# A change to a kernel

A Trainium2 kernel in raw Bass. Each change is traced through the code before it is run; then its result is given, and at the end why.

## The inputs

From the reference program:

~~~python
D_MODEL = 1024
BATCH = 1
SEQ = 256
DEPTH = 2
GRID_W = 64
CTX_LEN = 256
N_MIXERS = 2
GLA_HEADS = 4
GLA_DK = D_MODEL // 2
GLA_DV = D_MODEL
GLA_DK_HEAD = GLA_DK // GLA_HEADS
GLA_DV_HEAD = GLA_DV // GLA_HEADS
GLA_LOW_RANK = 16
GLA_GATE_NORM = 16.0
GLA_CHUNK = 64
ROPE_BASE = 10000.0
NA_HEADS = 16
NA_HEAD_DIM = D_MODEL // NA_HEADS
NA_KH = 8
NA_KW = 16
D_FF = 2816
CONV_W = 3
EPS = 1e-6
DEPTH_2 = 1
N_META = 16
D_MIX = D_MODEL
D_HYENA = D_MIX // 2
D_HGRN = D_MIX - D_HYENA
HYENA_ORDER = 2
SHORT_CONV = 3
FILTER_EMB = 33
FILTER_BANDS = (FILTER_EMB - 1) // 2
FILTER_HIDDEN = 64
DECAY_TARGET = 1e-2
FAST_DECAY_PCT = 0.3
SLOW_DECAY_PCT = 1.5
HGRN_HEAD_DIM = 128
HGRN_HEADS = D_HGRN // HGRN_HEAD_DIM
CHUNK = 64
N_GROUPS = 8
EXPERTS_PER_GROUP = 8
N_EXPERTS = N_GROUPS * EXPERTS_PER_GROUP
TOP_K = 2
D_EXPERT = D_MODEL // 2
MOE_BLOCK = 128
D_HYENA_PROJ = (HYENA_ORDER + 1) * D_HYENA
D_HGRN_PROJ = 5 * D_HGRN
D_IN_PROJ = D_HYENA_PROJ + D_HGRN_PROJ
def setup_inputs(seed=0):
    out = dict(first_inputs(seed))
    for name, value in second_inputs(seed + 1).items():
        if name != "x":
            out[name + "_2"] = value
    return out
def setup_inputs(seed=0):
    import zlib
    import numpy as np
    out = dict(_drawn_inputs(seed))
    spreads = {}
    factors = {'norm1_g': 3.395,
     'norm2_g': 3.411,
     'ffn_conv_b': 3.646,
     'gla_a_b': 3.18,
     'gla_norm_g': 5.121,
     'na_rpb': 7.567,
     'conv_b_2': 2.674,
     'filt_freq_2': 6.135,
     'hyena_norm_2': 5.34,
     'lb_fwd_2': 8.0,
     'lb_bwd_2': 8.0,
     'hgrn_norm_2': 6.954,
     'norm_mix_2': 3.166,
     'norm_ffn_2': 4.088,
     'norm_final_2': 5.642}
    for name, (base, spread) in spreads.items():
        noise = np.random.default_rng([zlib.crc32(name.encode()), seed]).standard_normal(out[name].shape)
        drawn = base * np.exp(spread * noise) if base else spread * noise
        out[name] = __import__('jax').numpy.asarray(drawn.astype(out[name].dtype))
    for name, factor in factors.items():
        out[name] = (out[name] * factor).astype(out[name].dtype)
    return out
~~~

## The kernel

This version passes the check below. Parts that the changes do not touch are left out, as marked.

~~~python
from contextlib import ExitStack
import numpy as np
import concourse.bass as bass
from concourse import mybir
F32 = mybir.dt.float32
F32R = mybir.dt.float32r
I32 = mybir.dt.int32
U32 = mybir.dt.uint32
ALU = mybir.AluOpType
ACT = mybir.ActivationFunctionType
AX_X = mybir.AxisListType.X
P = 128
D = 1024
DC = D // P
# ... lines 15 to 17 left out
FC = D_FF // P
# ... lines 19 to 29 left out
NE, NG, EPG = 64, 8, 8
DE = 512
# ... lines 32 to 35 left out
GE = P // 32
NGRP = NE // GE
EXTRA = (2 * NT - 1) // WIN
MIDDLE = NGRP // 2
# ... lines 40 to 44 left out
LOG_EXP = "natural_log_exp_and_others"
# ... lines 46 to 65 left out
KR_N = 8 + NE + P
# ... lines 67 to 70 left out
def first_block_slabs():
    out = []
    def add(kind, layer, index, kc, w, free, slot, after=None):
# ... lines 74 to 84 left out
    turn = [0]
# ... lines 86 to 103 left out
def build(nc, d, out):
    ctx = ExitStack()
    with ctx:
# ... lines 107 to 116 left out
        S = Sems()
        pb = [ctx.enter_context(nc.psum_tensor(f"bank{i}", [P, 512], F32)) for i in range(8)]
# ... lines 119 to 128 left out
        eps = sb("eps", [P, 1])
# ... lines 130 to 154 left out
        ident = ka[:, 0:128]
# ... lines 156 to 250 left out
        r_lg, r_t1, r_t2 = t(2, NG + NE), t(2, NE), t(2, NE)
        r_sm, r_oh, r_M = t(20, 2), t(6, 16), t(3, 2, NE)
        r_cnt, r_key, r_gate, r_kg, r_kx = t(7, NE), t(2, 2), t(2, 2), t(2, 2), t(2, 2)
# ... lines 254 to 256 left out
        z_tok, r_h2 = t(2, D), t(2, D)
        e_xw, y_at = t(2, DC, P), t.at[0]
        y_g = t(2, D)
        r_S, r_Sg, r_SgT = t(2, 2, P), t(2, 2, P), t(2, 2 * P)
        e_sg, e_hid, e_hT = t(2, 256), t(2, 256), t(2, P)
        n_acc, n_rstd = t(2, 4), t(2, 2)
# ... lines 263 to 265 left out
        kr, wr, gains, late_free = t(KR_N), t(DC, NG + NE), t(2, D), t(512)
# ... lines 267 to 271 left out
        for n, (_, _, _, kc, w, f, s, after) in enumerate(slabs):
# ... lines 273 to 288 left out
            return FIRST["ada"] + g if g < ADA_EARLY else FIRST["ada_late"] + g - ADA_EARLY
        spec_slab, out2_slab = FIRST["in2"] + 6, FIRST["out2"]
        spec_ring, out2_ring = [slot_of[spec_slab + i] for i in range(2)], [slot_of[out2_slab + i] for i in range(2)]
        spec = [ring[r][:, 0:6 * HY].rearrange("p (a b) -> p a b", b=HY) for r in spec_ring]
        hy_tmp = ring[spec_ring[0]][:, 6 * HY:8 * HY].rearrange("p (a b) -> p a b", b=HY)
        f_hs, f_hd = [ring[r][:, 0:6 * HY].rearrange("p (o a b) -> p o a b", o=2, b=HY) for r in out2_ring]
        e_slot = [arena[:, slot_at[0]:slot_at[0] + 4096], arena[:, slot_at[1]:slot_at[1] + 4096], ring[spec_ring[0]][:, :], hflat,
                  ring[spec_ring[1]][:, :], xflat, ring[out2_ring[0]][:, :], ring[out2_ring[1]][:, :]]
        ones_flat = ones[:, :, :].rearrange("p a b -> p (a b)")
        NINTH = NSLOT
# ... lines 299 to 308 stand in the diff
        GLA_AHEAD = 5
        g_scan = kg[:, KG["scan"][0]:KG["scan"][0] + TT]
        G_ORDER = [[4, 5, 6, 7, 0, 1, 2, 3], [7, 6, 5, 4, 3, 2, 1, 0]]
        def g_u(i, c):
            return pb[2 + c % 2][:, 256 * (i % 4 // 2):256 * (i % 4 // 2) + 256]
        def block32(x, late):
            return x.rearrange("p (c n) -> p c n", n=CH)[:, :, CH // 2 * late:CH // 2 * late + CH // 2]
        A_CONV = 2 * FC
        H_TILES = [(N_META, 128), (N_META + 128, 128), (0, N_META)]
# ... lines 318 to 329 left out
        def norm_plan(name, chunks):
            norms[name] = (seen[0], seen[1])
            seen[0] += chunks
# ... lines 333 to 341 left out
        def _(sp):
            sp.dma_start(xT[:, :, :], d["xT"].rearrange("p (c t) -> p c t", t=TT)).then_inc(S["xT_in"], 16)
            for n in range(len(slabs)):
                if free[n]:
                    sp.wait_ge(S[free[n][0]], free[n][1])
                if n == out2_slab:
                    sp.wait_ge(S["spec_mm"], 10)
                kc, w = slabs[n][3:5]
                sp.dma_start(place[n], d["slabs"][n, :, 0:kc * w].rearrange("p (c n) -> p c n", n=w)).then_inc(S[landed[n][0]], 16)
            weights = (d["w_gate_2"], d["w_up_2"], d["w_down_2"])
            def load(n):
                if n == NINTH:
                    sp.wait_ge(S["hyena_y"], HC)
                    sp.wait_ge(S["n_act"], 4)
                    for i, home in enumerate(ninth):
                        if i == 6:
                            sp.wait_ge(S["h2_tr"], 5)
                        sp.dma_start(home, weights[n % 3][n // 3, :, 512 * i:512 * i + 512]).then_inc(S["xT_in"], 16)
                    return
                s, use = slot_and_use(n)
                if n < NSLOT:
                    sp.wait_ge(S[first_free[n][0]], first_free[n][1])
# ... lines 364 to 369 stand in the diff
            sp.wait_ge(S["tables"], 1)
            table = r_tab.bitcast(I32)
            n_extra = sp.value_load(table[0:1, EXTRA:EXTRA + 1], min_val=0, max_val=EXTRA)
            with sp.Fori(0, EXTRA) as j:
                with sp.If(j < n_extra):
                    e = sp.value_load(table[0:1, bass.ds(j, 1)], min_val=0, max_val=NE - 1)
                    sp.wait_ge(S["gu_mm"], GE * MIDDLE)
                    sp.wait_ge(S["down_mm"], GE * MIDDLE)
                    sp.wait_ge(S["x_done"], j + 1)
                    for part in range(3):
                        v = weights[part][bass.ds(e, 1), :, :].rearrange("o p n -> p (o n)")
                        sp.dma_start(e_slot[part], v).then_inc(S["x_in"], 16)
            sp.wait_ge(S["x_done"], n_extra + 1)
            for n in range(3 * GE * MIDDLE, 3 * NE):
                load(n)
            sp.wait_ge(S["out_set"], 1)
            sp.dma_start(out[0:P, :], r_h2[:, 0, :]).then_inc(S["stored"], 16)
            sp.wait_ge(S["stored"], 32)
        @block.gpsimd
        def _(pool):
# ... lines 390 to 393 left out
            pool.memset(eps[:, :], EPS).then_inc(S["ones_set"], 1)
            for hd in range(8):
                h, p = hd // 2, hd % 2
                for i, (x, y) in enumerate(((g_e3[:, two(h, p), :], g_qk[:, h, :]), (g_tm[:, p, :], g_qk[:, 4 + h, :]))):
# ... lines 398 to 455 left out
            pool.dma_start(gains, d["k_gains"]).then_inc(S["route_in"], 16)
        @block.tensor
        def _(pe):
# ... lines 459 to 462 left out
            def norm_chunk(name, c, chunks, bank, T, n):
# ... lines 464 to 467 left out
                mm(pb[bank][:, 0:T], ON[n], sq[:, (q0 + c) % 2, 0:T], start=c == 0, stop=c == chunks - 1).then_inc(S["sq_used"], 1)
# ... lines 469 to 529 left out
            def ada_products(g, bank, o):
                w = got(ada_slab(g))
                for c in range(DC):
                    for j in range(4):
                        last = mm(bank[32 * j:32 * j + 32, o:o + P], ada_sc[:, c, :], w[:, c, P * j:P * j + P], start=c == 0, stop=c == DC - 1,
                                  skip_group_check=True)
# ... lines 536 to 540 left out
            def ada_turn(g):
# ... lines 542 to 544 left out
                pe.transpose(pb[2 + g % 2][:, 0:P], ada_rows_sb[:, g % 2, :], ident).then_inc(S["ada_tr"], 1)
# ... lines 546 to 647 left out
            def scan_out(h):
# ... lines 649 to 652 left out
                for tt in range(4):
                    bank, o = pb[6 + tt // 2], 256 * (tt % 2)
# ... lines 655 to 687 left out
            for m in range(GLA_AHEAD):
                w = got(FIRST["gla_out"] + m // 4)
                for k in range(6):
                    mm(pb[m][:, :], w[:, k, 128 * (m % 4):128 * (m % 4) + 128], g_qk[:, 4 * (k % 2) + k // 2, :], start=k == 0, stop=False,
                       skip_group_check=True)
# ... lines 693 to 697 left out
            for m in range(DC):
# ... lines 699 to 701 left out
                for k in range(6 if m < GLA_AHEAD else 0, DC):
                    last = mm(pb[m % GLA_AHEAD][:, :], w[:, k, 128 * (m % 4):128 * (m % 4) + 128], g_qk[:, 4 * (k % 2) + k // 2, :], start=k == 0, stop=k == DC - 1,
                              skip_group_check=True)
# ... lines 705 to 747 left out
            def na_out(j):
# ... lines 749 to 758 left out
                for a in range(2):
                    last = mm(pb[j % 2][64 * a:64 * a + 64, 128:256], n_rs[:, (2 * j + a) % 6, 1:2].to_broadcast([P, 64]), ident, start=True, stop=True,
                              skip_group_check=True)
# ... lines 762 to 874 left out
            def head_out(h):
                tb, tm, tg, e2, e3, qe3 = q_set[h % 2]
                bank = pb[6 + h % 2]
# ... lines 878 to 881 left out
                for tt in range(2):
# ... lines 883 to 886 left out
                    for i, (c, dr, st) in enumerate(terms):
                        r0 = CH * (c % 2)
                        last = mm(bank[r0:r0 + CH, o:o + P], qe3[:, dr, CH * c:CH * c + CH], q_S[:, st, :], start=False, stop=i == len(terms) - 1,
                                  skip_group_check=True)
# ... lines 891 to 905 left out
            def spectrum(g):
                od, i = g // 5, g % 5
                bank = pb[g % 2]
# ... lines 909 to 912 left out
                for a, kt in enumerate(order):
                    r = 32 * (g % 4) if i < 4 else 0
                    rows = slice(r, r + 32) if kt == 2 else slice(0, P)
                    if i < 4:
                        last = mm(bank[:, :], dft_w(i, kt, r0=r), (f_hs if i < 2 else f_hd)[rows, od, kt, :], start=a == 0, stop=a == 2,
                                  skip_group_check=True)
# ... lines 919 to 966 left out
            for od in range(2):
                turn_b, dft_b, inv_b = HY_BANKS[od]
                for c in range(HC):
# ... lines 970 to 975 left out
                    for r in range(4):
                        last = mm(pb[turn_b[2]][32 * r:32 * r + 32, 128 * c:128 * c + 128], hy_u[:, c, LATE_T:T2], ident, start=True, stop=True,
                                  skip_group_check=True)
# ... lines 979 to 981 left out
                def late_tokens():
                    if not od:
                        pe.wait_ge(S["kd_cp"], A_KD + HEADS + 2)
                    for r, (i, ri) in enumerate(FOUR):
                        mm(pb[dft_b[i][ri]][:, :], dft_w(2 * ri + i, 2, r0=32 * r), u_tok[32 * r:32 * r + 32, 2, :], start=True, stop=False,
                           skip_group_check=True)
# ... lines 988 to 1017 left out
            TH = [(i, hf) for i in range(2) for hf in range(2)]
            def residual_and_scan(b):
                i, hf = TH[b]
# ... lines 1021 to 1052 left out
            mm(pb[1][:, 64:128], one1[:, :], r_M[:, 2, 0, :], start=False, stop=True, skip_group_check=True).then_inc(S["h2_tr"], 1)
# ... lines 1054 to 1056 left out
            def arrived(n):
                s, use = slot_and_use(n)
                name, before = e_in[s]
                pe.wait_ge(S[name], before + 16 * use)
                return e_slot[s]
# ... lines 1062 to 1083 left out
            def ninth_rows(c, q):
                return ninth[2 * c + q // 2][:, 256 * (q % 2):256 * (q % 2) + 256]
            def down(b, w):
                for a in range(2):
                    for half_ in range(2):
                        for q in range(4):
                            last = mm(pb[3 + b][32 * q:32 * q + 32, 0:256], e_hT[:, b, 64 * a + 32 * half_:64 * a + 32 * half_ + 32],
                                      w(2 * half_ + a, q), start=a + half_ == 0, stop=a + half_ == 2, skip_group_check=True)
                return last
            def combine_mm(buf, k, n):
                i, hf = TH[k]
                return mm(pb[(5, 6, 7, 5)[k]][:, :], r_SgT[0:n, buf, P * i:P * i + P], y_g[0:n, buf, 512 * hf:512 * hf + 512], start=True, stop=True)
            def gather_first():
                pe.wait_ge(S["S_set"], 1)
                for hf in range(2):
                    for c in range(4):
                        for i in range(2):
                            last = mm(pb[3 + hf][:, P * c:P * c + 32], r_h2[:, i, 512 * hf + P * c:512 * hf + P * c + P], r_S[:, 0, i, 0:32],
                                      start=i == 0, stop=i == 1, skip_group_check=True)
                    last.then_inc(S["xw_mm"], 1)
            def gather(g, hf):
                pe.wait_ge(S["S_set"], 2 * g + 1)
                if g >= 2:
                    pe.wait_ge(S["z_add"], 4 * (g - 1))
                gather_mm(g % 2, hf, P).then_inc(S["xw_mm"], 1)
            def slots_turned(g):
                pe.wait_ge(S["S_set"], 2 * g + 2)
                if g >= 2:
                    pe.wait_ge(S["z_add"], 4 * (g - 1))
                sgt_turn(g % 2, P).then_inc(S["sgt_mm"], 1)
            def combine(g):
                pe.wait_ge(S["y_act"], 2 * GE * (g + 1))
                pe.wait_ge(S["y_dve"], 2 * GE * (g + 1))
                pe.wait_ge(S["sgt_cp"], min(g + 2, NGRP))
                for k in range(4):
                    if k == 0 and g >= 1:
                        pe.wait_ge(S["z_add"], 4 * g)
                    if k == 3:
                        pe.wait_ge(S["z_add"], 4 * g + 1)
                    combine_mm(g % 2, k, P).then_inc(S["comb_mm"], 1)
            def expert(e):
                g, j, b = e // GE, e % GE, e % 2
# ... lines 1126 to 1128 left out
                if e >= 2:
                    pe.wait_ge(S["hid"], e - 1)
                gate_up(b, e_xw[:, g % 2, :, 32 * j:32 * j + 32], [arrived(3 * e + part).rearrange("p (c n) -> p c n", n=DE) for part in range(2)])\
                    .then_inc(S["gu_mm"], 1)
# ... lines 1133 to 1136 left out
                if j == 0 and g >= 1 and g != MIDDLE:
                    combine(g - 1)
                if j in (1, 2) and g + 1 < NGRP:
                    gather(g + 1, j - 1)
                if j == 3 and g + 1 < NGRP:
                    slots_turned(g + 1)
                pe.wait_ge(S["hid"], e + 1)
                hid_turn(b).then_inc(S["hid_tr"], 1)
                if 3 * e + 2 == NINTH:
                    pe.wait_ge(S["xT_in"], 16 + 16 * len(ninth))
                    w = ninth_rows
                else:
                    w = rows_of(arrived(3 * e + 2))
                pe.wait_ge(S["hT_cp"], e + 1)
                if e >= 2:
# ... lines 1152 to 1157 stand in the diff
            combine(MIDDLE - 1)
            pe.wait_ge(S["tables"], 1)
            n_extra = pe.value_load(r_tab.bitcast(I32)[0:1, EXTRA:EXTRA + 1], min_val=0, max_val=EXTRA)
            with pe.Fori(0, EXTRA) as j:
                with pe.If(j < n_extra):
                    pe.wait_ge(S["z_add"], 4 * MIDDLE)
                    pe.wait_ge(S["xw_cp1"], MIDDLE + 2)
                    pe.wait_ge(S["sgt_cp"], MIDDLE + 1)
                    pe.wait_ge(S["x_dve"], 7 * j + X_SET)
# ... lines 1167 to 1171 left out
                    gate_up(1, e_xw[:, 1, :, 0:32], [e_slot[part].rearrange("p (c n) -> p c n", n=DE) for part in range(2)]).then_inc(S["x_pe"], 1)
                    pe.wait_ge(S["x_dve"], 7 * j + X_HID)
                    for a in range(2):
                        last = mm(pb[2][:, 64 * a:64 * a + 64], e_hid[0:64, 1, P * a:P * a + P], ident[0:64, 0:64], start=True, stop=True)
                    last.then_inc(S["x_pe"], 1)
                    pe.wait_ge(S["x_act"], 2 * j + 2)
                    down(1, rows_of(e_slot[2])).then_inc(S["x_pe"], 1)
                    pe.wait_ge(S["x_dve"], 7 * j + X_Y)
                    for k in range(4):
                        if k == 3:
# ... lines 1182 to 1190 stand in the diff
            TABLE_OF = {ACT.Exp: LOG_EXP, ACT.Ln: LOG_EXP, ACT.Silu: ACT.Silu, ACT.Sigmoid: ACT.Sigmoid, ACT.Sin: ACT.Sin}
            def tables(name):
                if table[0] != name:
                    act.preload_act_table_set(LOG_EXP) if name == LOG_EXP else act.preload_act_table(name)
                    table[0] = name
            def A(out, in_, func, **kw):
                if func in TABLE_OF:
                    tables(TABLE_OF[func])
                return act.activation(out, in_, func, **kw)
            act.dma_start(cols[:, :], d["cols"]).then_inc(S["cols_in"], 16)
# ... lines 1201 to 1205 left out
            act.wait_ge(S["cols_in"], 16)
            act.wait_ge(S["zeroed"], 1)
            A(ada_sc[:, :, 0:2], col("c2", 0, 2 * DC).rearrange("p (c n) -> p c n", n=2), ACT.Silu).then_inc(S["sc_ready"], 1)
            def ada_read(g):
# ... lines 1210 to 1212 left out
                A(ada_rows_sb[:, g % 2, :], pb[4 + g % 2][:, 0:P], ACT.Copy).then_inc(S["ada_row"], 1)
            def late_read(b):
# ... lines 1215 to 1217 left out
                A(ada_late_sb[:, 0:ADA_BATCH[b], :], pb[5][:, 0:P * ADA_BATCH[b]].rearrange("p (a n) -> p a n", n=P), ACT.Copy).then_inc(S["ada_row"], 1)
            def copies(n, mmsem, evsem, bank, dst, func=ACT.Copy, scale=None, ahead=0):
                for u in range(n):
                    act.wait_ge(S[mmsem], ahead + u + 1)
                    o = dst(u)
                    b = bank(u)
                    A(o, b, func, **({} if scale is None else {"scale": scale(u)})).then_inc(S[evsem], 1)
            def copy(mmsem, count, evsem, bank, dst, func=ACT.Copy, **kw):
                act.wait_ge(S[mmsem], count)
                A(dst, bank, func, **kw).then_inc(S[evsem], 1)
            def square(q0, c, s, made=None):
# ... lines 1229 to 1232 left out
                last = A(sq[:, (q0 + c) % 2, 0:s.shape[1]], s, ACT.Square)
                if q0 == norms["fin"][0]:
                    last = A(sq[:, (q0 + c) % 2, NT:TT], s, ACT.Square, scale=col("fin", c))
                last.then_inc(S["sq_ready"], 1)
            def squares(name, chunks, src, made=None):
                q0, _ = norms[name]
                for c in range(chunks):
                    square(q0, c, src(c), made)
            def root_factor(name, chunks, bank, T):
                q0, i = norms[name]
                tables(LOG_EXP)
                act.wait_ge(S["ones_set"], 4)
                act.wait_ge(S["sq_used"], q0 + chunks)
                if i >= 1:
                    act.wait_ge(S["norm_done"], i)
                A(rstd[:, 0:T], pb[bank][:, 0:T], ACT.Ln, bias=eps[:, 0:1]).then_inc(S["rstd_ln"], 1)
                act.wait_ge(S["rstd_ln"], i + 1)
                A(rstd[:, 0:T], rstd[:, 0:T], ACT.Exp, scale=-0.5).then_inc(S["rstd_ready"], 1)
            def h_rounded(k, c, T):
                act.wait_ge(S["mod_h"], DC * k + c + 1)
                A((h_hi if k else g_h_hi)[:, c, 0:T], hT[:, c, 0:T], ACT.Copy).then_inc(S["h_hi"], 1)
            def modulate(name, l, which, T):
                for c in range(DC):
                    act.wait_ge(S["mod_xr"], DC * (2 * l + which) + c + 1)
                    for hf in range(T // NT):
# ... lines 1258 to 1265 left out
            def ffn_w_in_hi(l, i):
# ... lines 1267 to 1270 left out
                A(w_hi[i % 3], halves_of(place[n], i % 2), ACT.Copy).then_inc(S["w_hi"], 1)
            def half_hi(k, slab, done, before=None):
# ... lines 1273 to 1276 left out
                elif before:
                    act.wait_ge(S[before[0]], before[1])
                A(w_half[k % 3], half(place[n], k % 2), ACT.Copy).then_inc(S["w_hi"], 1)
            def ffn_w_out_hi(l, m):
# ... lines 1281 to 1286 left out
                A(wo_hi[m % 2], place[n], ACT.Copy).then_inc(S["w_hi"], 1)
            def ffn_out_prepared(l, T):
                act.wait_ge(S["ffn_in_mm"], 44 * (l + 1))
                for c in range(2, FC):
                    act.wait_ge(S["ffn_act"], 22 * l + (c + 1 if c < DC + 2 else FC))
                    A(f_hi(c, T), f_act[:, c, 0:T], ACT.Copy).then_inc(S["f_hi"], 1)
# ... lines 1293 to 1302 left out
            def ffn(l, T):
                for i in range(FC):
                    if i + 2 < FC:
                        ffn_w_in_hi(l, i + 2)
                    if i == FC - 1:
                        ffn_w_out_hi(l, 0)
                        for c in range(2):
                            A(f_hi(c, T), f_act[:, c, 0:T], ACT.Copy).then_inc(S["f_hi"], 1)
# ... lines 1311 to 1314 left out
                    A(f_t1[:, i % 4, 0:T], pb[2 * i % 6][:, 0:T], ACT.Identity, bias=col("fcb", FC * l + i),
                      scale=col("fcw", (3 * l + 1) * FC + i)).then_inc(S["ffn_mid"], 1)
                    act.wait_ge(S["ffn_conv"], 22 * l + i + 1)
                    A(f_t1[:, i % 4, 0:T], f_t1[:, i % 4, 0:T], ACT.Silu).then_inc(S["ffn_silu"], 1)
                ffn_out_prepared(l, T)
            act.wait_ge(S["xT_in"], 16)
# ... lines 1321 to 1323 left out
            A(g_aw1_hi, g_aw1, ACT.Copy).then_inc(S["w_hi"], 1)
            for g in range(ADA_EARLY):
                ada_read(g)
            def gla_w_in_hi(k):
# ... lines 1328 to 1333 left out
                A(g_w_hi[k % 2 + (2 if k >= 8 else 0)], half(place[n], k % 2), ACT.Copy).then_inc(S["w_hi"], 1)
# ... lines 1335 to 1351 left out
            def gate_log(hd):
# ... lines 1353 to 1357 left out
                A(e2, pb[4][:, :], ACT.Abs, bias=col("gab", HEADS * dr + h)).then_inc(S["gl_act"], 1)
                act.wait_ge(S["gl_act"], 3 * hd + 1)
                A(e2, e2, ACT.Exp, scale=-1.0).then_inc(S["gl_act"], 1)
                act.wait_ge(S["gl_act"], 3 * hd + 2)
                A(e2, e2, ACT.Ln, bias=one1[:, 0:1]).then_inc(S["gl_act"], 1)
            def decays(hd):
# ... lines 1364 to 1368 left out
                A(e2, tg, ACT.Exp, scale=-G_SCALE).then_inc(S["decay"], 1)
                A(tg, tg, ACT.Exp, scale=G_SCALE).then_inc(S["decay"], 1)
                A(block32(dk, dr), block32(dm, dr), ACT.Exp, scale=-G_SCALE).then_inc(S["decay"], 1)
                A(block32(dm, 1 - dr), block32(dm, 1 - dr), ACT.Exp, scale=G_SCALE).then_inc(S["decay"], 1)
# ... lines 1373 to 1473 left out
            A(meta_sq, meta, ACT.Square).then_inc(S["mix_act"], 1)
# ... lines 1475 to 1479 left out
            A(r_ln, pb[7][:, 0:NT], ACT.Ln, bias=eps[:, 0:1]).then_inc(S["rstd_ln"], 1)
            act.wait_ge(S["rstd_ln"], i + 1)
            A(main1(r_12), r_ln, ACT.Exp, scale=-1.0).then_inc(S["mix_act"], 1)
            A(rstd[:, 0:NT], r_ln, ACT.Exp, scale=-0.5).then_inc(S["rstd_ready"], 1)
            act.wait_ge(S["mix_dve"], 1)
            A(r_t, r_t, ACT.Ln, bias=eps[:, 0:1]).then_inc(S["mix_act"], 1)
            act.wait_ge(S["mix_act"], 3)
            A(r_t, r_t, ACT.Exp, scale=-0.5).then_inc(S["mix_act"], 1)
            for c in range(DC):
                act.wait_ge(S["mix_h"], c + 1)
                A(h2_hi[:, c, :], h2T[:, c, :], ACT.Copy).then_inc(S["h_hi"], 1)
# ... lines 1491 to 1493 left out
            for u in range(12):
# ... lines 1495 to 1497 left out
                A(hy_u[:, u, :], pb[u % 4][:, 0:T2], ACT.Identity, bias=col("cb2", u), scale=col("cw2", 12 + u)).then_inc(S["ffn_mid"], 1)
            act.wait_ge(S["lb_diff"], 1)
            A(lbv[:, 0:8], lbv[:, 0:8], ACT.Exp).then_inc(S["lb_exp"], 1)
# ... lines 1501 to 1512 left out
            A(q_lf[:, :, :], q_lf[:, :, :], ACT.Ln).then_inc(S["hg_lf"], 1)
# ... lines 1514 to 1516 left out
            def head_decays(h):
# ... lines 1518 to 1522 left out
                A(e2, tg, ACT.Exp, scale=-1.0).then_inc(S["decay"], 1)
                A(tg, tg, ACT.Exp).then_inc(S["decay"], 1)
                A(e3, main(tb), ACT.Exp).then_inc(S["decay"], 1)
                A(main(tm), main(tm), ACT.Exp).then_inc(S["decay"], 1)
                A(tm[:, 0, 0:N_META], tm[:, 0, 0:N_META], ACT.Exp).then_inc(S["decay"], 1)
            def head_keys(h):
# ... lines 1529 to 1532 left out
                A(q_kdt[:, 0:4, :], pb[3][:, :].rearrange("p (a n) -> p a n", n=P), ACT.Copy).then_inc(S["kd_cp"], 1)
            def head_norm(h):
                r = q_n[:, 2 * h:2 * h + 2]
                act.wait_ge(S["o_mm"], A_O + h + 1)
                for tt in range(2):
                    A(f_z[:, P * tt:P * tt + P], pb[6 + h % 2][:, P * tt:P * tt + P], ACT.Square, accum_out=r[:, tt:tt + 1]).then_inc(S["o_ev"], 1)
                act.wait_ge(S["o_ev"], A_EV + 4 * h + 2)
                A(r, r, ACT.Ln, bias=eps[:, 0:1], scale=1.0 / P).then_inc(S["o_ev"], 1)
                act.wait_ge(S["o_ev"], A_EV + 4 * h + 3)
                A(r, r, ACT.Exp, scale=-0.5).then_inc(S["o_ev"], 1)
            def spectrum_read(g):
# ... lines 1544 to 1546 left out
                A(spec[od][0:m, i, :], pb[g % 2][0:m, :], ACT.Copy).then_inc(S["spec_ev"], 1)
            head_decays(0)
            act.wait_ge(S["filt_arg"], 2)
            for o, sign in ((f_h, 1.0), (f_hn, -1.0)):
                A(o[0:HID, :], f_k[0:HID, :], ACT.Sin).then_inc(S["filt_sin"], 1)
                A(o[HID:2 * HID, :], f_k[0:HID, :], ACT.Sin, scale=sign).then_inc(S["filt_sin"], 1)
# ... lines 1553 to 1575 left out
            for h in range(HEADS):
                act.wait_ge(S["kd_tr"], A_KD + HEADS + 2 * (h // 2) + 2)
                o = 256 * (h % 2)
                A(y_cat[:, HC + h, N_META:T2], pb[6 + h // 2][:, o:o + 256], ACT.Copy, scale=col("hgn", h)).then_inc(S["kd_cp"], 1)
            for od in range(2):
                for i in range(3):
# ... lines 1582 to 1586 left out
                    A(u_tok[:, i, :], pb[HY_BANKS[od][0][i]][:, :], ACT.Copy).then_inc(S["u_cp"], 1)
            squares("hyena", HC, lambda c: hy_u[:, c, :], ("hy_z", HC, 1))
            root_factor("hyena", HC, 3, T2)
            tables(LOG_EXP)
            for b in range(4):
                i, hf = b // 2, b % 2
# ... lines 1593 to 1595 left out
                if b >= 2:
                    act.wait_ge(S["n_act"], b - 1)
                A(sq[:, hf, :], z_tok[:, i, 512 * hf:512 * hf + 512], ACT.Square, accum_out=n_acc[:, 0, b:b + 1]).then_inc(S["n_act"], 1)
            act.wait_ge(S["h2_set"], 5)
            A(n_rstd[:, 0, :], n_rstd[:, 0, :], ACT.Ln, bias=eps[:, 0:1], scale=1.0 / D).then_inc(S["n_act"], 1)
            act.wait_ge(S["n_act"], 5)
            A(n_rstd[:, 0, :], n_rstd[:, 0, :], ACT.Exp, scale=-0.5).then_inc(S["n_act"], 1)
            for i in range(2):
                act.wait_ge(S["h2_tr"], 2 * i + 1)
                A(r_h2T[:, 0:4, P * i:P * i + P], pb[4 + 2 * i][:, :].rearrange("p (c n) -> p c n", n=P), ACT.Copy).then_inc(S["h2T_act"], 1)
            for i in range(2):
                act.wait_ge(S["r_diff"], i + 1)
                A(r_oh[:, 4 + i, :], r_oh[:, 4 + i, :], ACT.Exp).then_inc(S["r_exp"], 1)
            tables(ACT.Silu)
            def silu(b):
                return A(e_sg[0:64, b, :], pb[b][0:64, 0:256], ACT.Silu)
            def hidden_turned(b):
                return A(e_hT[:, b, :], pb[2][:, 0:P], ACT.Copy)
            def gathered(g):
                act.wait_ge(S["xw_mm"], 2 * g + 3)
                n0 = 0 if g else 32
                A(e_xw[:, g % 2, 0:4, n0:P], pb[6][:, :].rearrange("p (c n) -> p c n", n=P)[:, :, n0:P], ACT.Copy).then_inc(S["xw_cp0"], 1)
            def slots_turned(g):
                act.wait_ge(S["sgt_mm"], g + 1)
                if g >= 2:
                    act.wait_ge(S["comb_mm"], 4 * (g - 1))
                A(r_SgT[:, g % 2, :], pb[5][:, 0:256], ACT.Copy).then_inc(S["sgt_cp"], 1)
            def expert(e):
                g, j, b = e // GE, e % GE, e % 2
                act.wait_ge(S["gu_mm"], e + 1)
                if e >= 2:
                    act.wait_ge(S["hid"], e - 1)
                silu(b).then_inc(S["silu"], 1)
# ... lines 1629 to 1631 left out
                if j == 1 and g + 1 < NGRP:
                    gathered(g + 1)
                if j == 3 and g + 1 < NGRP:
                    slots_turned(g + 1)
                act.wait_ge(S["hid_tr"], e + 1)
                if e >= 2:
                    act.wait_ge(S["down_mm"], e - 1)
                hidden_turned(b).then_inc(S["hT_cp"], 1)
                act.wait_ge(S["down_mm"], e + 1)
                if j == 0 and g >= 2:
                    act.wait_ge(S["comb_mm"], 4 * (g - 1))
                for q in range(2):
                    A(y_g[32 * j:32 * j + 32, g % 2, 256 * q:256 * q + 256], pb[3 + b][32 * q:32 * q + 32, 0:256], ACT.Copy).then_inc(S["y_act"], 1)
            act.sem_inc(S["x_done"], 1)
            act.wait_ge(S["xw_mm"], 1)
            A(e_xw[:, 0, 0:4, 0:32], pb[3][:, :].rearrange("p (c n) -> p c n", n=P)[:, :, 0:32], ACT.Copy).then_inc(S["xw_cp0"], 1)
            for e in range(GE * MIDDLE):
                expert(e)
            act.wait_ge(S["tables"], 1)
            n_extra = act.value_load(r_tab.bitcast(I32)[0:1, EXTRA:EXTRA + 1], min_val=0, max_val=EXTRA)
            with act.Fori(0, EXTRA) as j:
                with act.If(j < n_extra):
                    act.wait_ge(S["x_pe"], 8 * j + X_GU)
# ... lines 1655 to 1671 stand in the diff
        def _(dve):
            steps = [0]
            w_count = [0]
            def step(ins):
                steps[0] += 1
                ins.then_inc(S["dve_step"], 1)
                dve.wait_ge(S["dve_step"], steps[0])
            TTn, STT, TS = dve.tensor_tensor, dve.scalar_tensor_tensor, dve.tensor_scalar
            def rsq(name, T):
# ... lines 1681 to 1699 left out
            def norm_plain(name, T, chunks, dst, src, gain, done):
                rsq(name, T)
                for c in range(chunks):
                    STT(out=dst(c), in0=src(c), scalar=gain(c), in1=rstd[:, 0:T], op0=ALU.mult, op1=ALU.mult).then_inc(S[done], 1)
                dve.wait_ge(S[done], chunks)
                dve.sem_inc(S["norm_done"], 1)
            def residual(m, mmsem, done, bank, T, l, part, ahead=0):
                dve.wait_ge(S[mmsem], ahead + m + 1)
                for hf in range(T // NT):
                    v = xT[:, m, NT * hf:NT * hf + NT]
                    STT(out=v, in0=pb[bank][:, NT * hf:NT * hf + NT], scalar=mod[:, l, 8 * part + m, hf:hf + 1], in1=v,
                        op0=ALU.mult, op1=ALU.add).then_inc(S[done], 1)
            def taps(dst, src, w0, w2, halves, done):
# ... lines 1713 to 1715 left out
                step(STT(out=dv[:, :, 1:n], in0=sv[:, :, 0:n - 1], scalar=w0, in1=dv[:, :, 1:n], op0=ALU.mult, op1=ALU.add))
                STT(out=dv[:, :, 0:n - 1], in0=sv[:, :, 1:n], scalar=w2, in1=dv[:, :, 0:n - 1], op0=ALU.mult, op1=ALU.add)\
# ... lines 1718 to 1770 left out
            dve.wait_ge(S["cols_in"], 16)
# ... lines 1772 to 1799 left out
            def gate_min(hd):
# ... lines 1801 to 1805 left out
                TS(tm, pb[4][:, :], col("gab", HEADS * dr + h), 0.0, ALU.add, ALU.min).then_inc(S["gl_min"], 1)
# ... lines 1807 to 1832 left out
            def decayed(hd):
                h, dr, p = hd // 2, hd % 2, hd % 2
                q, k = g_qk[:, h, :], g_qk[:, 4 + h, :]
                for i, (b, x) in enumerate(((g_e2[:, p, :], k), (g_tg[:, p, :], q), (block32(g_dk[:, p, :], dr), block32(k, dr)),
                                            (block32(g_dm[:, p, :], 1 - dr), block32(q, 1 - dr)))):
                    dve.wait_ge(S["decay"], 7 * hd + i + 1)
                    if i in (2, 3):
                        STT(out=b, in0=b, scalar=1.0, in1=x, op0=ALU.min, op1=ALU.mult).then_inc(S["decayed"], 1)
# ... lines 1841 to 2155 left out
            for b in range(4):
                i, hf = b // 2, b % 2
# ... lines 2158 to 2235 left out
            def chosen(g):
                dve.wait_ge(S["S_set"], 2 * g)
                step(TS(r_kg, r_key, -float(KEY * GE * g), None, ALU.add))
                if g >= 2:
                    dve.wait_ge(S["xw_mm"], 2 * g)
                    dve.wait_ge(S["sgt_mm"], g - 1)
                choose(g % 2, P, r_kg).then_inc(S["S_set"], 1)
                weigh(g % 2, P, r_kg).then_inc(S["S_set"], 1)
            def gathered(g):
                dve.wait_ge(S["xw_mm"], 2 * g + 4)
                n0 = 0 if g else 32
                dve.tensor_copy(e_xw[:, g % 2, 4:8, n0:P], pb[7][:, :].rearrange("p (c n) -> p c n", n=P)[:, :, n0:P]).then_inc(S["xw_cp1"], 1)
            def hidden(b):
                return TTn(e_hid[0:64, b, :], e_sg[0:64, b, :], pb[b][64:128, 0:256], ALU.mult)
            def combined(k):
                i, hf = k // 2, k % 2
                z = z_tok[:, i, 512 * hf:512 * hf + 512]
                return TTn(z, z, pb[(5, 6, 7, 5)[k]][:, :], ALU.add)
            def added(g):
                for k in range(4):
                    dve.wait_ge(S["comb_mm"], 4 * g + k + 1)
                    if g >= 1 and k == 0:
                        dve.wait_ge(S["z_add"], 4 * g)
                    combined(k).then_inc(S["z_add"], 1)
# ... lines 2260 to 2279 left out
            def expert(e):
                g, j, b = e // GE, e % GE, e % 2
                dve.wait_ge(S["silu"], e + 1)
                if e >= 2:
                    dve.wait_ge(S["hid_tr"], e - 1)
                hidden(b).then_inc(S["hid"], 1)
                if e == 0:
                    gathered(0)
                if j == 0:
                    if g >= 1 and g != MIDDLE:
                        added(g - 1)
                    if g + 1 < NGRP:
                        chosen(g + 1)
                if j == 2 and g + 1 < NGRP:
                    gathered(g + 1)
                dve.wait_ge(S["down_mm"], e + 1)
                if j == 0 and g >= 2:
                    dve.wait_ge(S["comb_mm"], 4 * (g - 1))
                for q in range(2, 4):
                    dve.tensor_copy(y_g[32 * j:32 * j + 32, g % 2, 256 * q:256 * q + 256], pb[3 + b][32 * q:32 * q + 32, 0:256]).then_inc(S["y_dve"], 1)
            choose(0, P, r_key).then_inc(S["S_set"], 1)
            dve.wait_ge(S["xw_mm"], 2)
            dve.tensor_copy(e_xw[:, 0, 4:8, 0:32], pb[4][:, :].rearrange("p (c n) -> p c n", n=P)[:, :, 0:32]).then_inc(S["xw_cp1"], 1)
# ... lines 2303 to 2305 left out
            step(dve.tensor_copy(cnt, pb[2][:, 0:NE]))
            for e in range(GE * MIDDLE):
# ... lines 2308 to 2312 left out
                if e - 2 == EXTRA:
                    dve.sem_inc(S["tables"], 1)
            added(MIDDLE - 1)
            n_extra = dve.value_load(r_tab.bitcast(I32)[0:1, EXTRA:EXTRA + 1], min_val=0, max_val=EXTRA)
            with dve.Fori(0, EXTRA) as j:
                with dve.If(j < n_extra):
                    dve.wait_ge(S["x_done"], j + 1)
                    dve.wait_ge(S["z_add"], 4 * MIDDLE)
                    dve.tensor_copy(r_cur, r_off[:, bass.ds(j, 1)]).then_inc(S["x_dve"], 1)
                    dve.wait_ge(S["x_dve"], 7 * j + X_OFF)
                    TS(r_kx, r_key, r_cur, None, ALU.subtract).then_inc(S["x_dve"], 1)
                    dve.wait_ge(S["x_dve"], 7 * j + X_KEY)
                    for i in range(2):
                        TS(r_S[:, 1, i, 0:WIN], iota[:, 0:WIN], r_kx[:, 0, i:i + 1], None, ALU.is_equal).then_inc(S["x_one"], 1)
                        TS(r_T[:, i, 0:WIN], iota[:, 0:WIN], r_kx[:, 1, i:i + 1], None, ALU.is_equal).then_inc(S["x_one"], 1)
                        TS(r_Sg[:, 1, i, 0:WIN], iota[:, 0:WIN], r_kx[:, 0, i:i + 1], r_gate[:, 0, i:i + 1], ALU.is_equal, ALU.mult).then_inc(S["x_one"], 1)
                        TS(r_T[:, 2 + i, 0:WIN], iota[:, 0:WIN], r_kx[:, 1, i:i + 1], r_gate[:, 1, i:i + 1], ALU.is_equal, ALU.mult).then_inc(S["x_one"], 1)
                    dve.wait_ge(S["x_one"], 8 * j + 8)
                    TTn(r_S[:, 1, :, 0:WIN], r_S[:, 1, :, 0:WIN], r_T[:, 0:2, 0:WIN], ALU.add)
                    TTn(r_Sg[:, 1, :, 0:WIN], r_Sg[:, 1, :, 0:WIN], r_T[:, 2:4, 0:WIN], ALU.add).then_inc(S["x_dve"], 1)
                    dve.wait_ge(S["x_pe"], 8 * j + X_GATHER)
                    for hf in range(2):
                        dve.tensor_copy(e_xw[:, 1, 4 * hf:4 * hf + 4, 0:WIN], pb[6 + hf][:, :].rearrange("p (c n) -> p c n", n=P)[:, :, 0:WIN])
                    dve.tensor_copy(r_SgT[0:WIN, 1, :], pb[5][0:WIN, 0:256]).then_inc(S["x_dve"], 1)
                    dve.wait_ge(S["x_act"], 2 * j + 1)
                    hidden(1).then_inc(S["x_dve"], 1)
                    dve.wait_ge(S["x_pe"], 8 * j + X_DOWN)
                    for q in range(4):
                        last = dve.tensor_copy(y_g[0:WIN, 1, 256 * q:256 * q + 256], pb[4][32 * q:32 * q + WIN, 0:256])
                    last.then_inc(S["x_dve"], 1)
                    for k in range(4):
                        dve.wait_ge(S["x_pe"], 8 * j + X_DOWN + k + 1)
                        if k == 3:
                            dve.wait_ge(S["x_dve"], 7 * j + X_Z)
                        last = combined(k)
# ... lines 2348 to 2360 stand in the diff
        return np.pad(a, ((0, 0), (0, P - n)))
    parts = {"c2": np.stack([np.reshape(i["c"], (DC, P)), np.reshape(i["c_ctx"], (DC, P))], 1), "n1": i["norm1_g"], "n2": i["norm2_g"],
             "fin": i["final_g"], "ada_b2": np.repeat(np.reshape(i["ada_b"], (96, P)), 2, 0), "fcw": i["ffn_conv_w"], "fcb": i["ffn_conv_b"], "gab": i["gla_a_b"],
             "gng": i["gla_norm_g"], "cw2": i["conv_w_2"], "cb2": i["conv_b_2"], "skip": i["filt_skip_2"], "hyn": i["hyena_norm_2"],
             "lb": np.stack([i["lb_fwd_2"], i["lb_bwd_2"]]), "hgn": i["hgrn_norm_2"], "nmix": i["norm_mix_2"],
             "fb1": i["filt_b1_2"], "fb2": i["filt_b2_2"], "ffr": i["filt_freq_2"]}
    return np.ascontiguousarray(np.concatenate([c(parts[n], HID if n in ("fb1", "fb2", "ffr") else P) for n, _ in COLS]).T)
def bias_windows(rpb):
    rows = NT // GRID
# ... lines 2370 to 2376 left out
def constants():
# ... lines 2378 to 2418 left out
    k_r = np.concatenate([np.tile(np.arange(8, 0, -1, dtype=f), (P, 1)), np.tile(KEY * np.arange(NE, dtype=f), (P, 1)),
# ... lines 2420 to 2461 left out
~~~

## The check

Each version is built for the chip and then run in the instruction-level simulator with its race detector on. The run must end, and the outputs must be finite and agree with the reference within bounds. A version can fail by a data race, a semaphore race, a deadlock, NaN or inf, wrong values, a read of memory that it has not written, or a refusal by the build. The simulator fills memory that was never written with NaN and refuses most reads of bytes that still belong to an earlier tile.

## Change 1, to the kernel above

~~~diff
--- before.py
+++ after.py
@@ -299,10 +299,14 @@
         ninth = [sq[:, 0, :], sq[:, 1, :], rstd[:, :], ones_flat, cols[:, 0:512], late_free, y_g[:, 1, 0:512], y_g[:, 1, 512:1024]]
         def slot_and_use(n):
             return (n, 1) if n < NSLOT else ((n - 1) % NSLOT, (n - 1) // NSLOT + 1)
+        LAST_HALVES = {3 * NE - 2: 7, 3 * NE - 1: 2}
         first_free = [("gate_y", 6 * HEADS), ("gate_y", 6 * HEADS), ("yf", 6), ("idft_mm", 2 * HC), ("idft_mm", 2 * HC), ("z_mm", 4),
                       ("proj_mm", 19), ("proj_mm", 20)]
         e_ring = {2: spec_ring[0], 4: spec_ring[1], 6: out2_ring[0], 7: out2_ring[1]}
         e_in = [(f"slab_in{e_ring[i]}", count[e_ring[i]]) if i in e_ring else (f"expert_in{i}", 0) for i in range(NSLOT)]
+        N_ACT = 6
+        z_bank = [pb[k] for k in (5, 6, 7, 3)]
+        last_y = y_g[:, 0, 0:256]
         sems = S
         block = ctx.enter_context(nc.Block())
         G_SCALE = 1.0 / GATE_NORM
@@ -364,6 +368,10 @@
                 else:
                     o = n - NSLOT - (1 if n <= 2 * NSLOT else 0)
                     sp.wait_ge(S["gu_mm" if o % 3 < 2 else "down_mm"], o // 3 + 1)
+                if n in LAST_HALVES:
+                    sp.dma_start(e_slot[s][:, 0:2048], weights[n % 3][n // 3, :, 0:2048]).then_inc(S[e_in[LAST_HALVES[n]][0]], 16)
+                    sp.dma_start(e_slot[s][:, 2048:4096], weights[n % 3][n // 3, :, 2048:4096]).then_inc(S[e_in[s][0]], 16)
+                    return
                 sp.dma_start(e_slot[s], weights[n % 3][n // 3, :, :]).then_inc(S[e_in[s][0]], 16)
             for n in range(3 * GE * MIDDLE):
                 load(n)
@@ -1152,6 +1160,52 @@
                     pe.wait_ge(S["y_act"], 2 * (e - 1))
                     pe.wait_ge(S["y_dve"], 2 * (e - 1))
                 down(b, w).then_inc(S["down_mm"], 1)
+            def last_expert(e):
+                def seeded(k):
+                    i, hf = TH[k]
+                    mm(z_bank[k][:, :], ident, z_tok[:, i, 512 * hf:512 * hf + 512], start=True, stop=False, skip_group_check=True)
+                pe.wait_ge(S["sgt_cp"], NGRP + 1)
+                for k in range(3):
+                    seeded(k)
+                pe.wait_ge(S["y_act"], 2 * e)
+                pe.wait_ge(S["y_dve"], 2 * e)
+                seeded(3)
+                for k, (i, hf) in enumerate(TH):
+                    mm(z_bank[k][:, :], r_SgT[0:P - 32, 1, P * i:P * i + P], y_g[0:P - 32, 1, 512 * hf:512 * hf + 512], start=False, stop=False, skip_group_check=True)
+                x = e_xw[:, 1, :, P - 32:P]
+                def quarters(bank, w, chunks):
+                    for c in chunks:
+                        for q in range(4):
+                            last = mm(bank[32 * q:32 * q + 32, 0:P], x[:, c, :], w[:, DE * c + P * q:DE * c + P * q + P], start=c == 0, stop=c == DC - 1,
+                                      skip_group_check=True)
+                    return last
+                def first_half(n):
+                    name, before = e_in[LAST_HALVES[n]]
+                    uses = max(slot_and_use(m)[1] for m in range(3 * NE) if slot_and_use(m)[0] == LAST_HALVES[n])
+                    pe.wait_ge(S[name], before + 16 * (uses + 1))
+                    return e_slot[slot_and_use(n)[0]]
+                quarters(pb[1], arrived(3 * e), range(DC)).then_inc(S["gu_mm"], 1)
+                quarters(pb[0], first_half(3 * e + 1), range(4))
+                quarters(pb[0], arrived(3 * e + 1), range(4, DC)).then_inc(S["gu_mm"], 1)
+                pe.wait_ge(S["hid"], e + 1)
+                pe.transpose(pb[2][:, 0:P], e_hid[:, 1, 0:P], ident).then_inc(S["hid_tr"], 1)
+                w = first_half(3 * e + 2)
+                pe.wait_ge(S["hT_cp"], e + 1)
+                for c in range(4):
+                    if c == 2:
+                        arrived(3 * e + 2)
+                    for q in range(4):
+                        last = mm(pb[4][32 * q:32 * q + 32, 0:256], e_hT[:, 1, 32 * c:32 * c + 32], w[:, D * c + 256 * q:D * c + 256 * q + 256], start=c == 0,
+                                  stop=c == 3, skip_group_check=True)
+                last.then_inc(S["down_mm"], 1)
+                pe.wait_ge(S["y_act"], 2 * e + 1)
+                pe.wait_ge(S["y_dve"], 2 * e + 1)
+                for i in range(2):
+                    for q in range(4):
+                        last = mm(z_bank[2 * i + q // 2][:, 256 * (q % 2):256 * (q % 2) + 256], r_SgT[32 * q:32 * q + 32, 0, P * i:P * i + P],
+                                  last_y[32 * q:32 * q + 32, :], start=False, stop=q % 2 == 1, skip_group_check=True)
+                        if q % 2:
+                            last.then_inc(S["comb_mm"], 1)
             gather_first()
             for e in range(GE * MIDDLE):
                 expert(e)
@@ -1182,9 +1236,16 @@
                             pe.wait_ge(S["x_dve"], 7 * j + X_Z)
                         combine_mm(1, k, WIN).then_inc(S["x_pe"], 1)
                     pe.wait_ge(S["x_done"], j + 2)
-            for e in range(GE * MIDDLE, NE):
+            for e in range(GE * MIDDLE, NE - 1):
                 expert(e)
-            combine(NGRP - 1)
+                if e == NE - 3:
+                    pe.wait_ge(S["z_add"], 4 * (NGRP - 1))
+                    pe.wait_ge(S["sgt_cp"], NGRP)
+                    for q in range(4):
+                        for i in range(2):
+                            last = mm(pb[5][32 * q:32 * q + 32, P * i:P * i + P], r_Sg[:, 1, i, P - 32:P], ident, start=True, stop=True, skip_group_check=True)
+                    last.then_inc(S["sgt_mm"], 1)
+            last_expert(NE - 1)
         @block.scalar
         def _(act):
             table = [None]
@@ -1655,17 +1716,36 @@
                     silu(1).then_inc(S["x_act"], 1)
                     act.wait_ge(S["x_pe"], 8 * j + X_TURN)
                     hidden_turned(1).then_inc(S["x_act"], 1)
-            for e in range(GE * MIDDLE, NE):
+            for e in range(GE * MIDDLE, NE - 1):
                 expert(e)
-            tables(LOG_EXP)
-            for i in range(2):
-                act.wait_ge(S["z_add"], 4 * NGRP - 2 + 2 * i)
-                A(r_h2[:, i, :], z_tok[:, i, :], ACT.Square, accum_out=n_acc[:, 1, i:i + 1]).then_inc(S["n_act"], 1)
-                act.wait_ge(S["n_act"], 7 + 3 * i)
-                A(n_rstd[:, 1, i:i + 1], n_acc[:, 1, i:i + 1], ACT.Ln, bias=eps[:, 0:1], scale=1.0 / D).then_inc(S["n_act"], 1)
-                act.wait_ge(S["n_act"], 8 + 3 * i)
-                A(n_rstd[:, 1, i:i + 1], n_rstd[:, 1, i:i + 1], ACT.Exp, scale=-0.5).then_inc(S["n_act"], 1)
-            act.wait_ge(S["out_set"], 2)
+                if e == NE - 3:
+                    act.wait_ge(S["sgt_mm"], NGRP + 1)
+                    act.wait_ge(S["comb_mm"], 4 * (NGRP - 1))
+                    A(r_SgT[:, 0, :], pb[5][:, 0:256], ACT.Copy).then_inc(S["sgt_cp"], 1)
+            def last_expert(e):
+                act.wait_ge(S["gu_mm"], e + 1)
+                act.wait_ge(S["hid"], e - 1)
+                A(e_sg[:, 1, 0:P], pb[1][:, 0:P], ACT.Silu).then_inc(S["silu"], 1)
+                tables(LOG_EXP)
+                act.wait_ge(S["hid_tr"], e + 1)
+                act.wait_ge(S["down_mm"], e - 1)
+                hidden_turned(1).then_inc(S["hT_cp"], 1)
+                act.wait_ge(S["down_mm"], e + 1)
+                A(last_y[0:64, :], pb[4][0:64, 0:256], ACT.Copy).then_inc(S["y_act"], 1)
+                for k in range(4):
+                    act.wait_ge(S["comb_mm"], 4 * (NGRP - 1) + 2 * (k // 2) + 2)
+                    if k == 2:
+                        act.wait_ge(S["z_add"], 4 * (NGRP - 1) + 2)
+                    i, hf = k // 2, k % 2
+                    A(z_tok[:, i, 512 * hf:512 * hf + 512], z_bank[k][:, :], ACT.Square, accum_out=n_acc[:, 1, k:k + 1]).then_inc(S["n_act"], 1)
+                act.wait_ge(S["z_add"], 4 * NGRP + 1)
+                A(n_rstd[:, 1, :], n_rstd[:, 1, :], ACT.Ln, bias=eps[:, 0:1], scale=1.0 / D).then_inc(S["n_act"], 1)
+                act.wait_ge(S["n_act"], N_ACT + 5)
+                A(n_rstd[:, 1, :], n_rstd[:, 1, :], ACT.Exp, scale=-0.5).then_inc(S["n_act"], 1)
+                act.wait_ge(S["n_act"], N_ACT + 6)
+                A(r_h2[:, 1, :], r_h2[:, 1, :], ACT.Copy, scale=n_rstd[:, 1, 1:2]).then_inc(S["n_act"], 1)
+            last_expert(NE - 1)
+            act.wait_ge(S["n_act"], N_ACT + 7)
             act.dma_start(out[P:2 * P, :], r_h2[:, 1, :]).then_inc(S["stored"], 16)
             act.wait_ge(S["stored"], 32)
         @block.vector
@@ -2348,13 +2428,27 @@
                         if k == 0:
                             last.then_inc(S["x_dve"], 1)
                     last.then_inc(S["x_done"], 1)
-            for e in range(GE * MIDDLE, NE):
+            for e in range(GE * MIDDLE, NE - 1):
                 expert(e)
-            added(NGRP - 1)
-            for i in range(2):
-                dve.wait_ge(S["n_act"], 9 + 3 * i)
-                dve.wait_ge(S["z_add"], 4 * NGRP - 2 + 2 * i)
-                STT(out=r_h2[:, i, :], in0=z_tok[:, i, :], scalar=n_rstd[:, 1, i:i + 1], in1=gains[:, 1, :], op0=ALU.mult, op1=ALU.mult).then_inc(S["out_set"], 1)
+            def last_expert(e):
+                dve.wait_ge(S["silu"], e + 1)
+                dve.wait_ge(S["gu_mm"], e + 2)
+                dve.wait_ge(S["hid_tr"], e - 1)
+                TTn(e_hid[:, 1, 0:P], e_sg[:, 1, 0:P], pb[0][:, 0:P], ALU.mult).then_inc(S["hid"], 1)
+                dve.wait_ge(S["down_mm"], e + 1)
+                dve.tensor_copy(last_y[64:128, :], pb[4][64:128, 0:256]).then_inc(S["y_dve"], 1)
+                for k in (2, 3, 0, 1):
+                    if k == 2:
+                        dve.wait_ge(S["comb_mm"], 4 * NGRP)
+                    if k < 2:
+                        dve.wait_ge(S["n_act"], N_ACT + 2)
+                    i, hf = k // 2, k % 2
+                    TTn(r_h2[:, i, 512 * hf:512 * hf + 512], z_bank[k][:, :], gains[:, 1, :][:, 512 * hf:512 * hf + 512], ALU.mult).then_inc(S["z_add"], 1)
+                dve.wait_ge(S["n_act"], N_ACT + 4)
+                TTn(n_rstd[:, 1, :], n_acc[:, 1, 0:4:2], n_acc[:, 1, 1:4:2], ALU.add).then_inc(S["z_add"], 1)
+                dve.wait_ge(S["n_act"], N_ACT + 6)
+                TS(r_h2[:, 0, :], r_h2[:, 0, :], n_rstd[:, 1, 0:1], None, ALU.mult).then_inc(S["out_set"], 1)
+            last_expert(NE - 1)
 def channel_columns(i):
     def c(a, n=P):
         a = np.asarray(a, np.float32).reshape(-1, n)
~~~

### Trace

1. Hunks in order.
- Setup: `LAST_HALVES = {190: 7, 191: 2}`, `N_ACT = 6`, `z_bank` = banks 5, 6, 7, 3, `last_y = y_g[:, 0, 0:256]`.
- SP `load`: weights 190 and 191 go as two DMAs. The first half increments the semaphore of slot 7 or slot 2, the second its own slot's.
- PE: new `last_expert` for e=63, seeding banks 5, 6, 7, 3 with z. After e=61, four 32-slot transposes go into bank 5 with one `sgt_mm`. `combine(15)` goes.
- ACT: extra `r_SgT[:, 0]` copy, a last expert, squares from PSUM, Ln, Exp, and scaling of `r_h2[:, 1]`.
- DVE: last product, half of `last_y`, gain products, sum of squares, scaling of `r_h2[:, 0]`.

2. Does the slot arithmetic give the right counts? `slot_and_use(190)` = (189 % 8, 189 // 8 + 1) = (5, 24), and 191 gives (6, 24). The earlier user of slot 5 is 182 (expert 60, down) and that of slot 6 is 183 (expert 61, gate). The waits are o=182, `down_mm` >= 61, and o=183, `gu_mm` >= 62. Both free the bytes properly. Slot 7 is last used by 184 with use 23, so `first_half(190)` waits for before + 16*24. Slot 2 is last used by 187 with use 24, so `first_half(191)` waits for before + 16*25. The totals are reachable.

3. Are the borrowed semaphores quiet when borrowed? Load 184 is expert 61's up weight. PE waits on it through `arrived(3 * e + part)` at e=61: slot 7's semaphore >= before + 16*23. The first half of 190 is issued once `down_mm` >= 61, which is expert 60's down product. In PE program order that precedes the wait on 184. Between them SP issues 185 (`gu_mm` >= 60), 186 (`gu_mm` >= 60), 187 (`down_mm` >= 60), 188 and 189 (`gu_mm` >= 61). None needs `gu_mm` >= 62, the first count that shows 184 landed. So 184 and half of 190 can be in flight together on one semaphore while PE still has to wait for the lower value.

4. The same for 191: its first half goes out at `gu_mm` >= 62. Load 187 is expert 62's up weight, whose wait sits in e=62 and comes before `gu_mm` 63. Again two DMAs share slot 2's semaphore, and the wait for before + 16*24 can be met by a mixture. Does issue on one SP queue close this? The Trainium skill's DMA page says completion is not FIFO per issuing engine, that sixteen engines each post +1, and that two in-flight DMAs sharing a semaphore can fill each other's count. No printed wait separates them, so the suspicion stands. In the earlier code each slot's next load waited for consumption of the previous one, so this overlap is new.

5. PSUM ownership for the seeds. Bank 5: PE waits `z_add` >= 60 and `sgt_cp` >= 16 before the transposes. ACT copies after `sgt_mm` >= 17 and raises `sgt_cp` to 17, and the seed waits for 17. Banks 6 and 7 were last read by `added(14)`, covered by `z_add` 60. Bank 3 is read by expert 62's y copies, and `y_act`, `y_dve` >= 126 come before `seeded(3)`. Those same waits order the `y_g[0:96, 1]` rows.

6. Expert products. Bank 1 was expert 61's and PE waited `hid` >= 62; bank 0 was 62's and `hid` >= 63 was waited. `gu_mm` goes to 64 after gate and 65 after up. ACT reads bank 1 at 64 while PE writes bank 0; DVE waits for 65. Chunks 0 to 3 of up use columns 0:2048, the first half exactly. Down chunks 0, 1 use D*c up to 2048, and c=2 calls `arrived(191)`. The column form D*c + 256*q agrees with `ninth_rows`. The hidden tile is [32q + slot, 128], its transpose gives columns 32c, and the down product takes those. Values agree.

7. Final combination: `r_SgT[32 * q:...]` with `last_y[32 * q:...]`, K=32, M=128, N=256. q=0 and q=1 are row tiles 0 and 32 and both write `z_bank[2i]`, in different columns; q=2 and q=3 share the next bank. The skill's PSUM page says two TensorE writes from different row tiles into one bank and quadrant can collide, and nothing separates these back-to-back products. This is a second hazard, met later. Whether the check's detector watches PE against PE is not shown.

8. Tail counts. `comb_mm` was 60; i=0 takes it to 62, i=1 to 64. ACT reads banks 5, 6 at 62 while PE writes 7, 3. DVE at 64 reads 7, 3 (`z_add` 61, 62); ACT's k=2 waits for 62. DVE's k=0, 1 wait `n_act` 8, which follows both ACT reads of banks 5 and 6. The squares end at `n_act` 10; DVE waits for 10, sums to `z_add` 65; ACT waits for 65, Ln makes 11, Exp 12, Copy 13. DVE's scaling of `r_h2[:, 0]` waits for 12, which followed 65, so its own writes 63, 64 are complete. SP stores at `out_set` 1, ACT at 13. No cycle, and each VectorE product takes one PSUM input.

9. Overwrites: squares land in `z_tok` after the seeds read it, ordered by `comb_mm`. `last_y` overwrites group 14's y after comb 60, ordered by `down_mm` 64. These hold.

10. Weighing: deadlock and wrong layout are closed. The slot-7 wait at expert 61 is the earliest fault: it can be met by increments of load 184 or of half 190, with no ordering on any printed line. The slot-2 wait follows, then the row-tile writes. What could still let it through is a detector that takes one queue's DMA increments as ordered. The forecast is a semaphore race, first on slot 7's semaphore.

Verdict before the run: it fails with a semaphore race (chance of passing: 40 in 100).

### Result

The version failed with a semaphore race.

~~~text
SemaphoreRace: PE (I-13607) waits for semaphore $101 slab_in0 >= 768, which can be met by SP (I-655) (incremented it to 768) and also by SP (I-667) (incremented it to 784): on hardware the wait may pass after either.
~~~

## Trying a fix

Step 3 found it. PE waits for 768 on slot 7's semaphore, `slab_in0`: load 184 (I-655) raises it to 768, the first half of 190 (I-667) to 784. A quiet semaphore is needed for 190; step 4's sharing by 187 and 191 is mended too.

~~~diff
--- before.py
+++ after.py
@@ -300,9 +300,9 @@
         def slot_and_use(n):
             return (n, 1) if n < NSLOT else ((n - 1) % NSLOT, (n - 1) // NSLOT + 1)
-        LAST_HALVES = {3 * NE - 2: 7, 3 * NE - 1: 2}
         first_free = [("gate_y", 6 * HEADS), ("gate_y", 6 * HEADS), ("yf", 6), ("idft_mm", 2 * HC), ("idft_mm", 2 * HC), ("z_mm", 4),
                       ("proj_mm", 19), ("proj_mm", 20)]
         e_ring = {2: spec_ring[0], 4: spec_ring[1], 6: out2_ring[0], 7: out2_ring[1]}
         e_in = [(f"slab_in{e_ring[i]}", count[e_ring[i]]) if i in e_ring else (f"expert_in{i}", 0) for i in range(NSLOT)]
+        LAST_HALVES = {3 * NE - 2: ("xT_in", 32 + 16 * len(ninth)), 3 * NE - 1: (e_in[7][0], e_in[7][1] + 16 * slot_and_use(3 * NE - 8)[1] + 16)}
         N_ACT = 6
         z_bank = [pb[k] for k in (5, 6, 7, 3)]
@@ -370,5 +370,5 @@
                     sp.wait_ge(S["gu_mm" if o % 3 < 2 else "down_mm"], o // 3 + 1)
                 if n in LAST_HALVES:
-                    sp.dma_start(e_slot[s][:, 0:2048], weights[n % 3][n // 3, :, 0:2048]).then_inc(S[e_in[LAST_HALVES[n]][0]], 16)
+                    sp.dma_start(e_slot[s][:, 0:2048], weights[n % 3][n // 3, :, 0:2048]).then_inc(S[LAST_HALVES[n][0]], 16)
                     sp.dma_start(e_slot[s][:, 2048:4096], weights[n % 3][n // 3, :, 2048:4096]).then_inc(S[e_in[s][0]], 16)
                     return
@@ -1181,7 +1181,6 @@
                     return last
                 def first_half(n):
-                    name, before = e_in[LAST_HALVES[n]]
-                    uses = max(slot_and_use(m)[1] for m in range(3 * NE) if slot_and_use(m)[0] == LAST_HALVES[n])
-                    pe.wait_ge(S[name], before + 16 * (uses + 1))
+                    name, count_in = LAST_HALVES[n]
+                    pe.wait_ge(S[name], count_in)
                     return e_slot[slot_and_use(n)[0]]
                 quarters(pb[1], arrived(3 * e), range(DC)).then_inc(S["gu_mm"], 1)
~~~

`xT_in` rests at 144 after the ninth weight's wait, long before `down_mm` 61, so 160 belongs to half 190 alone. Half 191 goes out at `gu_mm` 62, after PE's wait for load 184, so slot 7's semaphore is quiet then. All early issues stay. Risks: a left-out increment of `xT_in` would spoil its count, and the row-tile writes of step 7 remain, should the check watch them. Chance of passing: 80 in 100.

The patched version failed with a data race.

~~~text
PsumBankConflict: PSUM bank conflict (core 0): PE WRITE(bank5) and the earlier PE WRITE(bank5) both use PSUM bank 5, partitions 0-31, and nothing orders them: the earlier instruction is PE instruction #11332 and engine PE is only synchronized with PE instructions through #11331. PSUM collision: two Tensor Engine matmuls from different row tiles (stationary operands at SBUF partitions 0 and 32, tiling mode 32x128) write the same PSUM bank quadrant (partitions 0-127 and 0-127) without ordering. The PE array runs different row tiles of one tiling mode concurrently; on trn2 this is NRT error 1004 (PSUM_COLLISION) at 4 or more fp32 columns per matmul and silently wrong sums at 1-2 columns. Order the two with a semaphore wait, or put them on different banks. (neuron-cc's scheduler fences such pairs, in a pass concourse does not run; Tile serializes the accesses to each PSUM bank.)
[cut]
~~~

### A second try, on top of the first

The semaphore race no longer shows; the first try's cause stands, and step 7's hazard now appears. The message names PE's two writes into bank 5 from stationary operands at partitions 0 and 32. They are the q=0 and q=1 products of `last_expert`, with `r_SgT[32 * q:32 * q + 32, ...]`. For i=0, `z_bank[2 * i + q // 2]` is bank 5 for both; only columns differ. The waits for `y_act` and `y_dve` cover PE through #11331, and nothing covers #11332, the q=0 product. The pairs q=2, q=3 and those of i=1 repeat this in banks 6, 7 and 3. Each bank's odd product must wait for its even one. Issuing four even products first, in four banks, needs one completion wait. `sgt_mm`, finished at 17, can supply it.

~~~diff
--- before.py
+++ after.py
@@ -1200,10 +1200,14 @@
                 pe.wait_ge(S["y_act"], 2 * e + 1)
                 pe.wait_ge(S["y_dve"], 2 * e + 1)
-                for i in range(2):
-                    for q in range(4):
-                        last = mm(z_bank[2 * i + q // 2][:, 256 * (q % 2):256 * (q % 2) + 256], r_SgT[32 * q:32 * q + 32, 0, P * i:P * i + P],
-                                  last_y[32 * q:32 * q + 32, :], start=False, stop=q % 2 == 1, skip_group_check=True)
-                        if q % 2:
-                            last.then_inc(S["comb_mm"], 1)
+                for odd in range(2):
+                    for i in range(2):
+                        for q in (odd, odd + 2):
+                            last = mm(z_bank[2 * i + q // 2][:, 256 * (q % 2):256 * (q % 2) + 256], r_SgT[32 * q:32 * q + 32, 0, P * i:P * i + P],
+                                      last_y[32 * q:32 * q + 32, :], start=False, stop=q % 2 == 1, skip_group_check=True)
+                            if odd:
+                                last.then_inc(S["comb_mm"], 1)
+                    if not odd:
+                        last.then_inc(S["sgt_mm"], 1)
+                        pe.wait_ge(S["sgt_mm"], NGRP + 2)
             gather_first()
             for e in range(GE * MIDDLE):
~~~

The last even product raises `sgt_mm` from 17 to 18, and matmuls complete in order, so all four even writes are done before any odd one. ACT's wait for 17 came before, through `sgt_cp`. `comb_mm` still reaches 62 after banks 5 and 6 and 64 after 7 and 3. A left-out use of `sgt_mm` or a later fault in the new tail could still stop the run; neither is seen in the printed lines. Chance of passing: 82 in 100.

The patched version passed the check.

The run confirms that both faults are gone from the check; the patched version was not run on a chip. The patch cures them. Both half loads keep their early issue. What it gives up is overlap between the even and the odd products: an odd product now waits for all four even ones, those of other banks included. For weight 190, an SP wait for `gu_mm` >= 62 would also have ended the sharing, with a later issue. The first try's hunks had a run without the second's; the second's were run only on top of them.

## Why change 1 failed

The rule for the first fault is stated by the message and by the Trainium skill's DMA page: two DMAs in flight on one semaphore can fill each other's count. A chip could read part of weight 184 stale; not run. In the passing kernel each slot's next load waited for the product that consumed the previous one.

The second fault rests on the rule of the skill's PSUM page and of its message: queue order does not keep apart two TensorE writes from different row tiles of one tiling mode into one bank and quadrant, even at disjoint columns. A completion wait or an explicit drain between them, or putting them on different banks or quadrants, keeps them apart. Before the change, `combine_mm(g % 2, k, P)` made one product over all 128 partitions for each `k`, so the last combination was not split into row tiles.

The trace in hindsight. The forecast of a semaphore race, first on slot 7, was right. Step 3 decided it. Step 4's second overlap, on slot 2, is real by the same reasoning but was not the one reported; the first try removes it too. Step 1 is false in "four 32-slot transposes": the loops over `q` and `i` issue eight matmuls. Step 7's row-tile hazard was real: it stopped the first try, and the patched version orders those products. That also answers step 7's question whether the detector watches PE against PE: it does. Step 10's doubt about a detector that accepts one queue's increments as ordered is settled as well: it does not.

To carry over. When a split DMA borrows another slot's semaphore, check that every wait for that semaphore's lower counts has passed, or that the DMAs which those waits count have completed, before the borrowed DMA can be issued; order of issue on one queue does not supply this. When a product is split into row tiles of one tiling mode, check that those sharing a bank and quadrant have a completion wait or an explicit drain between them.
